# A change to a kernel

A Trainium2 kernel in Tile for eight cores. Each change is traced through the code before it is run; then its result is given, and at the end why.

## The inputs

From the reference program:

~~~python
D_MODEL = 2048
BATCH = 1
SEQ = 256
DEPTH = 1
D_CONV = 512
N_CONV_GROUPS = 4
D_ATT = 1024
N_HEADS = 8
HEAD_DIM = 128
D_CFM = 512
N_CFM_GROUPS = 4
D_MIX = D_CONV + D_ATT + D_CFM
D_IN = 3 * D_CONV + 3 * D_ATT + 2 * D_CFM
SHORT_CONV_W = 3
CFM_CONV_W = 31
MOBA_BLOCK = 256
MOBA_TOPK = 3
Q_CHUNK = 64
N_GROUPS = 4
EXPERTS_PER_GROUP = 8
N_EXPERTS = N_GROUPS * EXPERTS_PER_GROUP
TOPK_IN_GROUP = 2
D_EXPERT = 512
ROW_BLOCK = 128
EPS = 1e-6
NEG = -1e30
kernel_name = 'hymba_parallel_conv_moba_conformer_hmoe'
_drawn_inputs = setup_float32
def setup_float32(seed: int = 0) -> dict:
    key = jax.random.key(0)
    ks = jax.random.split(key, 20)
    L, D = DEPTH, D_MODEL
    def nrm(k, shape, scale):
        return jax.random.normal(k, shape, jnp.float32) * scale
    return {
        'x': nrm(ks[0], (BATCH, SEQ, D), 1.0),
        'norm1_g': 1.0 + nrm(ks[1], (L, D), 0.01),
        'w_in': nrm(ks[2], (L, D, D_IN), D ** -0.5),
        'conv_a_w': nrm(ks[3], (L, SHORT_CONV_W, D_CONV), SHORT_CONV_W ** -0.5),
        'conv_c_w': nrm(ks[4], (L, CFM_CONV_W, D_CFM), CFM_CONV_W ** -0.5),
        'conv_c_b': nrm(ks[5], (L, D_CFM), 0.01),
        'ln_c_g': 1.0 + nrm(ks[6], (L, D_CFM), 0.01),
        'ln_c_b': nrm(ks[7], (L, D_CFM), 0.01),
        'w_out': nrm(ks[8], (L, D_MIX, D), D_MIX ** -0.5),
        'norm2_g': 1.0 + nrm(ks[9], (L, D), 0.01),
        'router_g_w': nrm(ks[10], (L, D, N_GROUPS), D ** -0.5),
        'router_g_b': nrm(ks[11], (L, N_GROUPS), 0.01),
        'router_e_w': nrm(ks[12], (L, D, N_EXPERTS), D ** -0.5),
        'router_e_b': nrm(ks[13], (L, N_EXPERTS), 0.01),
        'w_gate': nrm(ks[14], (L, N_EXPERTS, D, D_EXPERT), D ** -0.5),
        'w_up': nrm(ks[15], (L, N_EXPERTS, D, D_EXPERT), D ** -0.5),
        'w_down': nrm(ks[16], (L, N_EXPERTS, D_EXPERT, D), D_EXPERT ** -0.5),
        'final_g': 1.0 + nrm(ks[17], (D,), 0.01),
    }
def setup_float32(seed=0):
    import zlib
    import numpy as np
    out = dict(_drawn_inputs(seed))
    spreads = {}
    factors = {'norm1_g': 2.909,
     'conv_c_b': 3.441,
     'ln_c_g': 14.004,
     'ln_c_b': 49.054,
     'norm2_g': 3.218,
     'router_g_b': 8.883,
     'router_e_b': 19.693,
     'final_g': 180.779}
    for name, (base, spread) in spreads.items():
        noise = np.random.default_rng([zlib.crc32(name.encode()), seed]).standard_normal(out[name].shape)
        drawn = base * np.exp(spread * noise) if base else spread * noise
        out[name] = __import__('jax').numpy.asarray(drawn.astype(out[name].dtype))
    for name, factor in factors.items():
        out[name] = (out[name] * factor).astype(out[name].dtype)
    return out
def setup_inputs():
    return {k: jnp.asarray(v).astype(jnp.bfloat16) for k, v in setup_float32(0).items()}
~~~

## The kernel

This version passes the check below. Parts that the changes do not touch are left out, as marked.

~~~python
import numpy as np
import concourse.bass as bass
from concourse import mybir
from concourse.libnrt import PhysicalAddress, get_dma_mask_from_physical, logical_to_physical_core_id
BF = mybir.dt.bfloat16
F16 = mybir.dt.float16
F32 = mybir.dt.float32
ALU = mybir.AluOpType
ACTF = mybir.ActivationFunctionType
AX = mybir.AxisListType
AXES = ("core_a", "core_b", "hbm")
EPS = 1e-6
C = 64
C0 = 64
NE = 4
NB = 3
def input_shard_spec():
    return {
        "conv_a_w": (None, None, AXES),
        "conv_c_w": (None, None, AXES),
        "conv_c_b": (None, AXES),
        "ln_c_g": (None, AXES),
        "ln_c_b": (None, AXES),
        "w_out": (None, None, AXES),
        "router_g_w": (None, AXES, None),
        "router_e_w": (None, AXES, None),
        "w_gate": (None, AXES, None, None),
        "w_up": (None, AXES, None, None),
        "w_down": (None, AXES, None, None),
    }
def _core_of_rank(arm, rank):
    phys = logical_to_physical_core_id(arm.logical - arm.logical % 8 + rank, arm.node_id_4)
    return PhysicalAddress.from_phys(phys), get_dma_mask_from_physical(arm.pa.phys, phys)
def _consts(nc):
    p = np.arange(128)
    grp = (p[:, None] // 4 == p[None, :] // 4).astype(np.float32) / 2048
    slope = np.zeros((8, 128, 2), np.float32)
    for r in range(8):
        slope[r, :, 0] = 2.0 ** (-(r + 1))
        slope[r, :, 1] = 32 * r
    return (
        nc.inline_tensor(grp.astype(np.float32), name="ktab_f"),
        nc.inline_tensor(slope.reshape(1024, 2), name="ktab_slope"),
    )
def kernel(tc, ins, outs):
    nc = tc.nc
    out = outs[0][0]
    tab_f, tab_slope = _consts(nc)
    sy, act, dve, pool_e, pe = nc.sync, nc.scalar, nc.vector, nc.gpsimd, nc.tensor
    stream = []
    def load(out_ap, in_ap, units=10):
        i = sy.dma_start(out=out_ap, in_=in_ap)
        size = 1
        for d in out_ap.shape:
            size *= d
        total = size = -(-size // 65536)
        for prev, psize in reversed(stream):
            total += psize
            if total > units:
                tc.add_manual_dep(
                    i.ins,
                    prev.ins.name,
                    mybir.DependencyInfo(mybir.DependencyClass.Sync, mybir.DependencyReason.DATA),
                    reason="stream depth",
                )
                break
        stream.append((i, size))
    with (
        tc.sbuf_pool(name="const", bufs=1) as cst,
        tc.sbuf_pool(name="wts", bufs=1) as wp,
    ):
        st_lg = cst.tile([128, 2, 37], F32, name="lg")
        xn_all = cst.tile([128, 2, 8, 256], BF, name="xn_all")
        identb = cst.tile([128, 128], BF, name="identb")
        tri = cst.tile([128, 128], BF, name="tri")
        sel = cst.tile([128, 16], BF, name="sel")
        iota_all = cst.tile([128, C], BF, name="iota_all")
        iota = cst.tile([128, C], BF, name="iota")
        identf = cst.tile([128, 128], F32, name="identf")
        grpf = cst.tile([128, 128], F32, name="grpf")
        own = cst.tile([128, 2, 32], BF, name="own")
        slope = cst.tile([128, 2], F32, name="slope")
        gT2 = cst.tile([128, 16], F32, name="gT2")
        rbias = cst.tile([128, 36], BF, name="rbias")
        gf = cst.tile([128, 512], BF, name="gf")
        onesb = cst.tile([128, 128], BF, name="onesb")
        onesf = cst.tile([128, 128], F32, name="onesf")
        x_sb = wp.tile([128, 2, 2048], BF, name="x_sb", tag="Xg0")
        xv = ins["x"][0].rearrange("(c p) d -> p c d", p=128)
        w12 = wp.tile([128, 16, 256], BF, name="w12", tag="Xg3")
        win = ins["w_in"][0].rearrange("(k p) c -> p k c", p=128)
        def load_x(q):
            load(x_sb[:, :, 512 * q : 512 * q + 512], xv[:, :, 512 * q : 512 * q + 512])
        def load_w12(q):
            load(w12[:, 4 * q : 4 * q + 4], win[:, 4 * q : 4 * q + 4, bass.ds(sec_sp, 256)])
        load_x(0)
        load_x(1)
        load_x(2)
        pid_sp = sy.partition_id()
        par_sp, duo_sp = pid_sp % 2, pid_sp // 2
        sec_sp = par_sp * 512 + duo_sp % 2 * 4096 + pid_sp // 4 * 256 + 512
        load_w12(0)
        load_x(3)
        load_w12(1)
        load_w12(2)
        load_w12(3)
        pid_dve = dve.partition_id()
        par_dve = pid_dve % 2
        par_pe = pe.partition_id() % 2
        pid_pool = pool_e.partition_id()
        epst = cst.tile([128, 1], F32, name="epst")
        act.preload_act_table_set("natural_log_exp_and_others")
        pool_e.memset(onesb[:], 1.0)
        pool_e.affine_select(out=identb[:], in_=onesb[:], pattern=[[-1, 128]], compare_op=ALU.is_equal, fill=0.0, base=0, channel_multiplier=1)
        pool_e.memset(epst[:], EPS)
        def rsqrt(dst, src, scale, part=slice(0, 128)):
            act.activation(dst, src, ACTF.Ln, bias=epst[part], scale=scale)
            act.activation(dst, dst, ACTF.Exp, scale=-0.5)
        pool_e.memset(onesf[:], 1.0)
        pool_e.tensor_copy(identf[:], identb[:])
        def load_expert(e, slot, depth=10, nk=2):
            gs = ins["w_gate"][0, e].rearrange("(p k) f -> p k f", p=128)
            us = ins["w_up"][0, e].rearrange("(p k) f -> p k f", p=128)
            ds_ = ins["w_down"][0, e].rearrange("(k p) f -> p k f", p=128)
            gt, dt_ = [], []
            for q in range(4):
                g = wp.tile([128, 2, 4, 512], BF, name="wgu", tag=f"{slot}g{q}")
                gt.append(g)
                for s in range(0, 4, nk):
                    k0 = 4 * q + s
                    load(g[:, 0, s : s + nk, :], gs[:, k0 : k0 + nk], depth)
                    load(g[:, 1, s : s + nk, :], us[:, k0 : k0 + nk], depth)
            for q in range(4):
                d = wp.tile([128, 4, 512], BF, name="wd", tag=f"{slot}d{q}")
                dt_.append(d)
                for s in range(0, 4, nk):
                    if e == 3 and q == 3:
                        load(d[:, :, 128 * s : 128 * s + 256], ds_[:, :, 512 * q + 128 * s : 512 * q + 128 * s + 256])
                    else:
                        load(d[:, s : s + nk], ds_[:, s : s + nk, 512 * q : 512 * q + 512], depth)
            return gt, dt_
        with tc.sbuf_pool(name="pa", bufs=1) as pa, tc.psum_pool(name="psd", bufs=1) as pd, tc.psum_pool(name="psa", bufs=7) as psp:
            def bank():
                return psp.tile([128, 512], F32, name="bk", tag="bk")
            def bankb():
                return psp.tile([128, 1024], BF, name="bkb", tag="bk")
            ln_src = pa.tile([1, 512], F32, name="ln_src")
            ln_dst = pa.tile([8, 512], F32, name="ln_dst")
            ac_src = pa.tile([128, 2, 256], BF, name="ac_src")
            ac_dst = pa.tile([128, 8, 2, 256], BF, name="ac_dst")
            yb_src = pa.tile([128, 256], F16, name="yb_src")
            yb_dst = pa.tile([128, 8, 256], F16, name="yb_dst")
            st_src = pa.tile([128, 2, 37], F32, name="st_src")
            st_dst = pa.tile([128, 8, 2, 37], F32, name="st_dst")
            xn_src = pa.tile([128, 2, 256], BF, name="xn_src")
            kvq = pa.tile([128, 3, 256], F32, name="kvq")
            t12 = pa.tile([128, 2, 256], F32, name="t12")
            cc_ctx = tc.collective(
                replica_groups=[list(range(8))],
                shared_outs=[ln_dst[:], ac_dst[:], yb_dst[:], st_dst[:], xn_all[:], kvq[:], t12[:]],
                sems=8,
            )
            cc = cc_ctx.__enter__()
            s_ln, s_ya, s_yb, s_st, s_xn, s_yc, s_pr, s_qd = cc.sems
            gv = pa.tile([16, 128], BF, name="gv")
            act.dma_start(out=gv[:], in_=ins["norm1_g"][0].rearrange("(k p) -> k p", p=128))
            wq = wp.tile([128, 8, 256], BF, name="wq", tag="Xd0")
            wx = [wp.tile([128, 8, 256], BF, name="wx_", tag=f"Xd{1 + h}") for h in range(2)]
            wb = wp.tile([128, 16, 64], BF, name="wb", tag="Xd3")
            for dst, off, wid in (
                (wb[:], 0, 64),
                (None, 2560, 256),
                (wq, 1536, 256),
            ):
                if off == 2560:
                    sy.dma_start(out=slope[:], in_=tab_slope[bass.ds(pid_sp * 128, 128), :])
                for h in range(2):
                    if off == 2560:
                        for g in range(0, 8, 4):
                            load(wx[h][:, g : g + 4], win[:, 8 * h + g : 8 * h + g + 4, bass.ds(par_sp * 1024 + duo_sp * 256 + off, 256)])
                    elif off == 1536:
                        for g in range(4 * h, 4 * h + 4, 2):
                            load(wq[:, g : g + 2], win[:, bass.ds(par_sp * 8 + g, 2), bass.ds(duo_sp * 256 + off, 256)])
                    else:
                        load(dst[:, 8 * h : 8 * h + 8], win[:, 8 * h : 8 * h + 8, bass.ds(pid_sp * wid + off, wid)])
            cw = pa.tile([31, 128], BF, name="cw")
            dve.memset(cw[:], 0.0)
            pool_e.dma_start(out=cw[28:31, 0:64], in_=ins["conv_a_w"][0])
            pool_e.dma_start(out=cw[:, 64:128], in_=ins["conv_c_w"][0])
            cvec = pa.tile([128, 3], BF, name="cvec")
            dve.memset(cvec[:], 0.0)
            for i, n in enumerate(("conv_c_b", "ln_c_g", "ln_c_b")):
                pool_e.dma_start(out=cvec[64:128, i : i + 1], in_=ins[n][0].rearrange("(p o) -> p o", o=1))
            rwa = pa.tile([128, 2, 4], BF, name="rwa")
            rwb = pa.tile([128, 2, 32], BF, name="rwb")
            pool_e.dma_start(out=rwa[:], in_=ins["router_g_w"][0].rearrange("(p m) e -> p m e", p=128))
            pool_e.dma_start(out=rwb[:], in_=ins["router_e_w"][0].rearrange("(p m) e -> p m e", p=128))
            rrow = pa.tile([1, 36], BF, name="rrow")
            pool_e.dma_start(out=rrow[:, 0:4], in_=ins["router_g_b"][0:1, :])
            pool_e.dma_start(out=rrow[:, 4:36], in_=ins["router_e_b"][0:1, :])
            g2l = pa.tile([128, 18], BF, name="g2l")
            pool_e.dma_start(
                out=g2l[:, 0:2],
                in_=ins["norm2_g"][0, bass.ds(pid_pool * 256, 256)].rearrange("(p m) -> p m", p=128),
            )
            pool_e.dma_start(out=g2l[:, 2:18], in_=ins["norm2_g"][0].rearrange("(p k) -> p k", p=128))
            gT = pa.tile([128, 16], F32, name="gT")
            cwT = pa.tile([128, 31], F32, name="cwT")
            cvf = pa.tile([128, 5], F32, name="cvf")
            R = pa.tile([128, 256], F32, name="R")
            hi = wp.tile([128, 16, 256], BF, name="hi", tag="Xg1")
            lo = wp.tile([128, 16, 256], BF, name="lo", tag="Xg2")
            scr = wp.tile([128, 2048], BF, name="scr", tag="Bd3")
            scr2 = wp.tile([128, 2048], BF, name="scr2", tag="Bd2")
            bias = pa.tile([128, 2, 256], F32, name="bias")
            g2f = pa.tile([128, 2], F32, name="g2f")
            rwg = pa.tile([128, 2, 36], F32, name="rwg")
            xl = pa.tile([128, 2, 256], BF, name="xl")
            xl_flat = xl[:].rearrange("p a b -> p (a b)")
            wac = pa.tile([128, 8, 256], BF, name="wac")
            wyb = pa.tile([128, 8, 256], BF, name="wyb")
            wo = ins["w_out"][0]
            for h in range(2):
                load(wac[0:64, 4 * h : 4 * h + 4], wo[256 * h : 256 * h + 256].rearrange("(r p) c -> p r c", p=64), 7)
                load(wac[64:128, 4 * h : 4 * h + 4], wo[1536 + 256 * h : 1792 + 256 * h].rearrange("(r p) c -> p r c", p=64), 7)
            for h in range(4):
                load(wyb[:, 2 * h : 2 * h + 2], wo[512 + 256 * h : 768 + 256 * h].rearrange("(r p) c -> p r c", p=128), 7)
            eA = load_expert(0, "A", 7, 1)
            def fpa(name, w=256):
                return pa.tile([128, w], F32, name=name)
            ms = tc.manual_schedule(engines={mybir.EngineType.PE, mybir.EngineType.Activation, mybir.EngineType.DVE, mybir.EngineType.Pool})
            ms.__enter__()
            cbuf = wp.tile([128, 4, 256], F32, name="cbuf", tag="Bd1")
            zbuf = wp.tile([128, 1024], F32, name="zbuf", tag="Bd0")
            zp, dr = zbuf[:, 0:286], zbuf[:, 512:768]
            pT = pa.tile([128, 2, 256], F32, name="pT")
            pool_e.memset(zp[:, 0:30], 0.0)
            pool_e.memset(pT[:, 1, 0:128], 0.0)
            pool_e.tensor_copy(cvf[:, 0:3], cvec[:])
            pool_e.tensor_scalar(cvf[:, 3:5], cvec[:, 1:3], -1.0, None, ALU.mult)
            pool_e.tensor_copy(g2f[:], g2l[:, 0:2])
            pool_e.tensor_copy(gT2[:], g2l[:, 2:18])
            for m in range(2):
                pool_e.tensor_scalar(rwg[:, m, 0:4], rwa[:, m], g2f[:, m : m + 1], None, ALU.mult)
                pool_e.tensor_scalar(rwg[:, m, 4:36], rwb[:, m], g2f[:, m : m + 1], None, ALU.mult)
            dps = pd.tile([128, 512], F32, name="dps")
            def warm(n):
                for _ in range(n):
                    pe.matmul(dps[:, 0:128], onesb[:], onesb[:], start=True, stop=True)
            def warm512(n):
                for _ in range(n):
                    pe.matmul(dps[:], onesb[:], xl_flat, start=True, stop=True)
            warm(20)
            gps = bankb()
            pe.transpose(gps[:, 0:16], gv[:], identb[0:16, 0:16])
            dve.tensor_copy(gT[:], gps[:, 0:16])
            dve.tensor_reduce(sel[:], identb[:].rearrange("p (b a) -> p a b", a=16), AX.X, ALU.max)
            p1 = bank()
            def xpose(k):
                xt = bankb()
                for c in range(2):
                    pe.transpose(xt[:, c * 128 : c * 128 + 128], x_sb[:, c, 128 * k : 128 * k + 128], identb[:])
                act.activation(hi[:, k], xt[:, 0:256], ACTF.Copy, scale=gT[:, k : k + 1])
                dve.scalar_tensor_tensor(lo[:, k], xt[:, 0:256], gT[:, k : k + 1], hi[:, k], ALU.mult, ALU.subtract)
            def pstep(ps, w, k, mcols=128):
                pe.matmul(ps[0:mcols, 0:256], w[:, k], hi[:, k], start=(k == 0), stop=False)
                pe.matmul(ps[0:mcols, 0:256], w[:, k], lo[:, k], start=False, stop=(k == 15))
            p2 = bank()
            ss = pa.tile([128, 2, 4], F32, name="ss")
            rstd = pa.tile([128, 2], F32, name="rstd")
            rstdq = pa.tile([128, 2], F32, name="rstdq")
            def square(q):
                cols = slice(512 * q, 512 * q + 512)
                act.activation(scr[:, cols], x_sb[:, 0, cols], ACTF.Square, accum_out=ss[:, 0, q : q + 1])
                dve.scalar_tensor_tensor(scr2[:, cols], x_sb[:, 1, cols], 1.0, x_sb[:, 1, cols], ALU.mult, ALU.mult, accum_out=ss[:, 1, q : q + 1])
            LAG = 5
            for k in range(16 + LAG):
                if k < 16:
                    xpose(k)
                if k in (7, 10, 13, 15):
                    square((7, 10, 13, 15).index(k))
                if k >= LAG:
                    pstep(p1, w12[:, :, 0:128], k - LAG)
                    pstep(p2, w12[:, :, 128:256], k - LAG)
            dve.tensor_reduce(rstd[:], ss[:], AX.X, ALU.add)
            rsqrt(rstd[:], rstd[:], 1.0 / 2048)
            for c in range(2):
                dve.tensor_scalar(dr[:, 128 * c : 128 * c + 128], identf[:], rstd[:, c : c + 1], None, ALU.mult)
            half = cbuf[:, 2:4]
            act.copy(half[:, 0], p1[:, 0:256])
            dve.tensor_copy(half[:, 1], p2[:, 0:256])
            act.preload_act_table_set("sigmoid_and_others")
            dve.tensor_scalar(rstdq[:], rstd[:], 128.0**-0.5, None, ALU.mult)
            dve.tensor_copy(xl[:], x_sb[:, :, bass.ds(pid_dve * 256, 256)])
            for arm in tc.SwitchCoreId([mybir.EngineType.Pool], n=128):
                rank = arm.logical % 8
                i, base = rank % 4, rank - rank % 4
                mine = t12[64 * (i // 2) : 64 * (i // 2) + 64, i % 2]
                for j in range(4):
                    part = half[64 * (j % 2) : 64 * (j % 2) + 64, j // 2]
                    if j != i:
                        dst, mask = _core_of_rank(arm, base + j)
                        cc.remote_dma(mine, part, remote_sem=s_qd, pid=dst.pnc, routing_id=dst.rid, dma_engine_mask=mask)
                pool_e.tensor_copy(mine, half[64 * (i % 2) : 64 * (i % 2) + 64, i // 2])
            cc.wait_inc(s_qd, 48, acquire=[t12[:]])
            rps = bank()
# ... lines 307 to 325 left out
            qbuf = wp.tile([128, 4, 256], F32, name="qbuf", tag="Bd3")
            pair_src, qT, vT = qbuf[:, 0:2], qbuf[:, 2], qbuf[:, 3]
            px = {}
            pq = {}
            def q_part(who, col, ks):
                for k in ks:
                    for i, t in enumerate((hi, lo)):
                        pe.matmul(pq[who][:, 0:256], wq[:, k, bass.ds(col, 128)], t[:, bass.ds(par_pe * 8 + k, 1)], start=(k + i == 0), stop=(k + i == 8))
# ... lines 334 to 342 left out
            v = pa.tile([128, 2, 128], F32, name="v")
            sc = [bank(), bank()]
            def value(c):
                pv = bank()
                pe.transpose(pv[:, 0:128], vT[:, 128 * c : 128 * c + 128], identf[:])
                return pv
# ... lines 349 to 351 left out
            sm = pa.tile([128, 2, 256], F32, name="sm")
            mx = pa.tile([128, 2, 3], F32, name="mx")
            ND = 20
# ... lines 355 to 389 left out
            xnT = pa.tile([128, 2, 256], F32, name="xnT")
# ... lines 391 to 406 left out
            def bstep(k):
                pe.matmul(p3[0:64, 0:256], wb[:, k], hi[:, k], start=(k == 0), stop=(k == 15))
                pe.matmul(p3[64:128, 0:256], wb[:, k], lo[:, k], start=(k == 0), stop=(k == 15))
# ... lines 410 to 466 left out
            for m in range(2):
                for r in range(8):
                    pe.matmul(xps[m][:, 0:256], wyb[:, r, bass.DynSlice(m, 128, step=2)], yb_dst[:, r], start=False, stop=False, skip_group_check=True)
            warm512(12)
            for m in range(2):
                for r in range(8):
                    for hl in range(2):
                        pe.matmul(xps[m][:, 0:256], wac[:, r, bass.DynSlice(m, 128, step=2)], ac_dst[:, r, hl], start=False, stop=(r == 7 and hl == 1), skip_group_check=True)
                if m == 0:
                    act.copy(xnT[:, m], xps[m][:, 0:256])
# ... lines 477 to 497 left out
        with (
            tc.sbuf_pool(name="pb", bufs=1) as pb,
            tc.psum_pool(name="psf", bufs=1) as psf,
            tc.psum_pool(name="psg", bufs=1) as psg,
            tc.psum_pool(name="psb", bufs=5) as psp,
        ):
            def bank():
                return psp.tile([128, 512], F32, name="bk", tag="bk")
            def bankb():
                return psp.tile([128, 1024], BF, name="bkb", tag="bk")
            eX = load_expert(2, "X")
            eC = load_expert(3, "A")
            load(grpf[:], tab_f[:])
            load(gf[:], ins["final_g"].rearrange("(o j f) -> o j f", o=1, j=4).to_broadcast([32, 4, 512]))
            experts = [eA, eB, eX, eC]
            order = {mybir.EngineType.PE, mybir.EngineType.Activation, mybir.EngineType.DVE}
# ... lines 514 to 516 left out
            rstd2 = cst.tile([128, 2], F32, name="rstd2")
# ... lines 518 to 520 left out
            gm = cst.tile([128, 2, 1], F32, name="gm")
            dve.tensor_reduce(gm[:], lg[:, :, 0:4], AX.X, ALU.max)
            eg = cst.tile([128, 2, 4], F32, name="eg")
            dve.tensor_tensor(eg[:], lg[:, :, 0:4], gm[:].to_broadcast([128, 2, 4]), ALU.subtract)
            pen = cst.tile([128, 2, 4], F32, name="pen")
            dve.tensor_scalar(pen[:], eg[:], 0.0, -1e30, ALU.is_lt, ALU.mult)
            act.activation(eg[:], eg[:], ACTF.Exp)
            le = cst.tile([128, 2, 32], F32, name="le")
            mx8 = cst.tile([128, 2, 8], F32, name="mx8")
# ... lines 530 to 537 left out
            lel = cst.tile([128, 2, NE], F32, name="lel")
            dve.tensor_copy(lel[:], le[:, :, bass.ds(pid_dve * NE, NE)])
            m1 = cst.tile([128, 2, NE], F32, name="m1")
            m2 = cst.tile([128, 2, NE], F32, name="m2")
            A = cst.tile([128, 2, NE], F32, name="A")
            Ab = cst.tile([128, 2, NE], BF, name="Ab")
            G = cst.tile([128, 2, NE], F32, name="G")
# ... lines 545 to 554 left out
            pos = cst.tile([128, 2, NE], F32, name="pos")
# ... lines 556 to 558 left out
            P = pb.tile([128, 2, NE, C], BF, name="P")
            GPd = pb.tile([128, 2, 3, 2, C], BF, name="GPd")
# ... lines 561 to 566 left out
            def gates():
                pg = cst.tile([128, 2, 1], F32, name="pg")
                dve.tensor_reduce(pg[:], eg[:], AX.X, ALU.add)
                e2 = cst.tile([128, 2, 1], F32, name="e2")
                dve.tensor_tensor(e2[:], mx8[:, :, 1:2], mx8[:, :, 0:1], ALU.subtract)
                act.activation(e2[:], e2[:], ACTF.Exp)
                gg = cst.tile([128, 2, 2], F32, name="gg")
# ... lines 574 to 579 left out
                cmax = cst.tile([128, 1], F32, name="cmax")
                cint = cst.tile([128, 1], mybir.dt.int32, name="cint")
                pos_x = cst.tile([128, 2, NB, NE], F32, name="pos_x")
                g_x = cst.tile([128, 2, NB, NE], F32, name="g_x")
# ... lines 584 to 589 left out
            h2T = pb.tile([128, 16, NE, C], BF, name="h2T")
            xnf = xn_all[:].rearrange("p c r f -> p c (r f)")
            fin = psf.tile([128, 512], F32, name="fin")
            fin2 = psf.tile([128, 512], F32, name="fin2")
# ... lines 594 to 598 left out
                        xnf[:, c, 512 * j : 512 * j + 512],
                        start=(c == 0),
                        stop=True,
                        tile_position=(0, 32 * j),
                        skip_group_check=True,
                    )
            xown = pb.tile([128, 512], BF, name="xown")
            for k in range(16):
                if k == 6:
                    gates()
                hp_ = bank()
                for c in range(2):
                    pe.matmul(hp_[:, 0 : NE * C], xnf[:, c, bass.DynSlice(k, 128, step=16)], P[:, c].rearrange("p e s -> p (e s)"), start=(c == 0), stop=(c == 1))
                dst = h2T[:, k].rearrange("p e s -> p (e s)")
                if k % 2 == 0 or k == 9:
                    act.activation(dst, hp_[:, 0 : NE * C], ACTF.Copy, scale=gT2[:, k : k + 1])
                else:
                    dve.tensor_scalar(dst, hp_[:, 0 : NE * C], gT2[:, k : k + 1], None, ALU.mult)
            act.copy(xown[:], fin[:])
            G, cint, pos_x, g_x = gate_tiles
            for c in range(2):
                for e in range(2):
                    pool_e.tensor_scalar(GPd[:, c, 0, e], iota[:], pos[:, c, e : e + 1], G[:, c, e : e + 1], ALU.is_equal, ALU.mult)
                for e in range(2, NE):
                    pool_e.tensor_scalar(GPd[:, c, e - 1], iota[:, None, :].to_broadcast([128, 2, C]), pos[:, c, e : e + 1], G[:, c, e : e + 1], ALU.is_equal, ALU.mult)
            gpt = pb.tile([128, 3, 256], BF, name="gpt")
            ms.__exit__(None, None, None)
            ms = tc.manual_schedule(engines=order)
            ms.__enter__()
            def by_owner(ap, order):
                return ap.rearrange(f"p {order} -> p c s a", c=2, s=8, a=16)
            y01 = pb.tile([128, 4, 512], BF, name="y01")
            y_sb = pb.tile([128, 2, 4, 256], BF, name="y_sb")
            def gate(gu, tag="hT0"):
                sg = pb.tile([128, 256], F32, name="sg")
                sl = act.activation(sg[:], gu[:, 0:256], ACTF.Silu)
                hb = pb.tile([128, 256], BF, name="hb", tag="b" + tag)
                dve.tensor_tensor(hb[:], sg[:], gu[:, 256:512], ALU.mult)
                return hb, sl, tag
            def turn(hb_):
                hb, sl, tag = hb_
                ht = bankb()
                for fi in range(2):
                    pe.transpose(ht[:, 128 * fi : 128 * fi + 128], hb[:, 128 * fi : 128 * fi + 128], identb[:])
                hT = pb.tile([128, 2, 2, C], BF, name="hT", tag=tag)
                dve.tensor_copy(hT[:].rearrange("p a b s -> p (a b s)"), ht[:, 0:256])
                return hT, sl
            def activate(gu, tag="hT0"):
                return turn(gate(gu, tag))
            def gu_step(gu, lhs, rhs, k):
                for h in range(2):
                    pe.matmul(gu[64 * h : 64 * h + 64, :], lhs, rhs[:, :, 256 * h : 256 * h + 256], start=(k == 0), stop=(k == 15))
            def gate_up_mm(e, gu=None, ks=range(16)):
                wgt, _ = experts[e]
                gu = gu or bank()
                for k in ks:
                    gu_step(gu, h2T[:, k, e], wgt[k // 4][:, :, k % 4], k)
                return gu
            def down(w, hT, dst, i):
                yp = bank()
                for f in range(4):
                    h, fi = f // 2, f % 2
                    for dh in range(2):
                        pe.matmul(yp[64 * dh : 64 * dh + 64, 0:256], hT[:, fi, h], w[:, f, 256 * dh : 256 * dh + 256], start=(f == 0), stop=(f == 3))
                if i % 2:
                    act.copy(dst, yp[:, 0:256])
                else:
                    dve.tensor_copy(dst, yp[:, 0:256])
            hb0 = gate(gate_up_mm(0, psg.tile([128, 512], F32, name="gu0", tag="g")))
            gu1 = gate_up_mm(1, ks=range(0, 8))
            gps2 = bankb()
            for e in range(3):
                for c in range(2):
                    pe.transpose(gps2[:, e * 256 + c * 128 : e * 256 + c * 128 + 128], GPd[:, c, e].rearrange("p u s -> p (u s)"), identb[:])
            for e in range(3):
                act.copy(by_owner(gpt[:, e], "(c s a)"), by_owner(gps2[:, 256 * e : 256 * e + 256], "(s c a)"))
            gate_up_mm(1, gu1, range(8, 16))
            hTs = [turn(hb0)[0]]
            hb1 = gate(gu1, "hT1")
            gu2 = gate_up_mm(2, ks=range(0, 8))
            hTs.append(turn(hb1)[0])
            for q in range(4):
                yp = bank()
                for f in range(4):
                    h, fi = f // 2, f % 2
                    for e in range(2):
                        pe.matmul(yp[64 * e : 64 * e + 64, :], hTs[e][:, fi, h], experts[e][1][q][:, f], start=(f == 0), stop=(f == 3))
                if q % 2:
                    act.copy(y01[:, q], yp[:])
                else:
                    dve.tensor_copy(y01[:, q], yp[:])
            gate_up_mm(2, gu2, range(8, 16))
            hb2 = gate(gu2, "hT1")
            sel4 = pb.tile([128, 4, 2, 128], BF, name="sel4")
            pool_e.memset(sel4[:], 0.0)
            for j in range(4):
                for c in range(2):
                    pool_e.tensor_copy(sel4[:, j, c, 64 * c : 64 * c + 64].rearrange("p (i j) -> p i j", j=4)[:, :, j], sel[:])
            perm = pb.tile([128, 128], BF, name="perm")
            pool_e.tensor_copy(perm[:].rearrange("p (i j) -> p j i", j=4), identb[:].rearrange("p (j i) -> p j i", j=4))
            extra = wp.tile([128, 2, 2048], BF, name="extra", tag="Bg3")
            pool_e.memset(extra[:], 0.0)
            ms.__exit__(None, None, None)
            load_max = nc.values_load(cint[0:1, 0:1], min_val=0, max_val=256, skip_runtime_bounds_check_because="a count of 256 tokens")
            with tc.If(load_max > C0, preferred_fallthrough_block=False):
                with tc.For_i(0, NB, 1) as b, tc.For_i(0, NE, 1) as e:
                    i = b * NE + e
                    sel_x = pb.tile([128, 2, 2], F32, name="sel_x")
                    dve.tensor_copy(sel_x[:, :, 0:1], pos_x[:].rearrange("p c b e -> p c (b e)")[:, :, bass.ds(i, 1)])
                    dve.tensor_copy(sel_x[:, :, 1:2], g_x[:].rearrange("p c b e -> p c (b e)")[:, :, bass.ds(i, 1)])
                    px = pb.tile([128, 2, C], BF, name="px")
                    gx = pb.tile([128, 2, 2, C], BF, name="gx")
                    for c in range(2):
                        dve.tensor_scalar(px[:, c], iota_all[:], sel_x[:, c, 0:1], rstd2[:, c : c + 1], ALU.is_equal, ALU.mult)
                        dve.tensor_scalar(
                            gx[:, c], iota_all[:, None, :].to_broadcast([128, 2, C]), sel_x[:, c, 0:1], sel_x[:, c, 1:2], ALU.is_equal, ALU.mult
                        )
                    gxt = pb.tile([128, 256], BF, name="gxt")
                    gxp = bankb()
                    for c in range(2):
                        pe.transpose(gxp[:, 128 * c : 128 * c + 128], gx[:, c].rearrange("p u s -> p (u s)"), identb[:])
                    act.copy(by_owner(gxt[:], "(c s a)"), by_owner(gxp[:, 0:256], "(s c a)"))
                    gs = ins["w_gate"][0, bass.ds(e, 1)].rearrange("o (p k) f -> p (o k) f", p=128)
                    us = ins["w_up"][0, bass.ds(e, 1)].rearrange("o (p k) f -> p (o k) f", p=128)
                    ds_ = ins["w_down"][0, bass.ds(e, 1)].rearrange("o (k p) f -> p (o k) f", p=128)
                    hz = pb.tile([128, 512], BF, name="hz")
                    dve.memset(hz[:], 0.0)
                    gu = bank()
                    pe.matmul(gu[:], hz[:, 0:128], hz[:], start=True, stop=True, skip_group_check=True)
                    with tc.For_i(0, 8, 1) as k2:
                        wx = wp.tile([128, 2, 2, 512], BF, name="wx", tag="Bd0")
                        pool_e.dma_start(out=wx[:, :, 0, :], in_=gs[:, bass.ds(k2 * 2, 2)])
                        pool_e.dma_start(out=wx[:, :, 1, :], in_=us[:, bass.ds(k2 * 2, 2)])
                        gsel = pb.tile([128, 2], F32, name="gsel")
                        dve.tensor_copy(gsel[:], gT2[:, bass.ds(k2 * 2, 2)])
                        hx = pb.tile([128, 2, C], BF, name="hx")
                        for kk in range(2):
                            hp_ = bank()
                            for c in range(2):
                                pe.matmul(hp_[:, 0:C], xnf[:, c, bass.DynSlice(k2 * 2 + kk, 128, step=16)], px[:, c], start=(c == 0), stop=(c == 1))
                            dve.tensor_scalar(hx[:, kk], hp_[:, 0:C], gsel[:, kk : kk + 1], None, ALU.mult)
                        for kk in range(2):
                            for h in range(2):
                                pe.matmul(
                                    gu[64 * h : 64 * h + 64, :], hx[:, kk], wx[:, kk, :, 256 * h : 256 * h + 256], start=False, stop=True, skip_group_check=True
                                )
                    hT, _ = activate(gu)
                    with tc.For_i(0, 4, 1) as qx:
                        dx = wp.tile([128, 4, 512], BF, name="dx", tag="Bd2")
                        pool_e.dma_start(out=dx[:], in_=ds_[:, :, bass.ds(qx * 512, 512)])
                        yx = pb.tile([128, 256], BF, name="yx")
                        down(dx, hT, yx[:], 1)
                        xb = [bank(), bank()]
                        for c in range(2):
                            for dh in range(2):
                                hs = slice(64 * dh, 64 * dh + 64)
                                pe.matmul(
                                    xb[dh][:, 256 * c : 256 * c + 256],
                                    gxt[hs, 128 * c : 128 * c + 128],
                                    yx[hs],
                                    start=(c == 0),
                                    stop=True,
                                    skip_group_check=True,
                                )
                        for dh in range(2):
                            o = extra[:, :, bass.ds(qx * 512 + 256 * dh, 256)]
                            dve.tensor_tensor(o, xb[dh][:].rearrange("p (c f) -> p c f", c=2), o, ALU.add)
            ms = tc.manual_schedule(engines=order)
            ms.__enter__()
            def scatter01(banks, q):
                for c in range(2):
                    for dh in range(2):
                        pe.matmul(
                            banks[dh][:, 256 * c : 256 * c + 256],
                            gpt[:, 0, 128 * c : 128 * c + 128],
                            y01[:, q, 256 * dh : 256 * dh + 256],
                            start=(c == 0),
                            stop=True,
                            skip_group_check=True,
                        )
            def scatter(banks, e, q, off, w, first):
                for c in range(2):
                    for dh in range(2):
                        hs = slice(64 * dh, 64 * dh + 64)
                        pe.matmul(
                            banks[dh][:, w * c : w * c + w],
                            gpt[hs, e - 1, 128 * c : 128 * c + 128],
                            y_sb[hs, e - 2, q, off : off + w],
                            start=(first[dh] and c == 0),
                            stop=True,
                            skip_group_check=True,
                        )
            gu3 = psg.tile([128, 512], F32, name="gu3", tag="g")
            accs = [[bank(), bank()]]
            scatter01(accs[0], 0)
            hT2, _ = turn(hb2)
            def evac(q):
                scatter(accs[q], 2, q, 0, 256, (False, False))
                for dh in range(2):
                    o = extra[:, :, 512 * q + 256 * dh : 512 * q + 256 * dh + 256]
                    dve.tensor_tensor(o, accs[q][dh][:].rearrange("p (c f) -> p c f", c=2), o, ALU.add)
            down(experts[2][1][0], hT2, y_sb[:, 0, 0], 1)
            accs.append([bank(), bank()])
            scatter01(accs[1], 1)
            evac(0)
            down(experts[2][1][1], hT2, y_sb[:, 0, 1], 1)
            gate_up_mm(3, gu3, range(0, 4))
            evac(1)
            for q in (2, 3):
                accs.append([bank(), bank()])
                scatter01(accs[q], q)
                down(experts[2][1][q], hT2, y_sb[:, 0, q], 1)
                gate_up_mm(3, gu3, range(4 * q - 4, 4 * q))
                evac(q)
            ms.__exit__(None, None, None)
            rs_dst = wp.tile([128, 4, 2, 512], BF, name="rs_dst", tag="Bg0")
            rs_src = wp.tile([128, 4, 2, 512], BF, name="rs_src", tag="Bg1")
            fall = wp.tile([128, 8, 512], BF, name="fall", tag="Bg2")
            fo = pb.tile([128, 512], BF, name="fo")
            pool_e.memset(fall[:], 0.0)
            with tc.collective(
                replica_groups=[list(range(8))],
                shared_outs=[rs_dst[:], fall[:]],
                sems=13,
            ) as cc:
                f1 = pb.tile([128, 2], F32, name="f1")
                ms = tc.manual_schedule(engines=order)
                ms.__enter__()
                gu = gate_up_mm(3, gu3, range(12, 16))
                fs = pb.tile([128, 512], BF, name="fs")
                fg = pb.tile([128, 512], F32, name="fg")
                pieces = [(q, 0, 512) for q in range(3)] + [(3, 0, 256), (3, 256, 256)]
                def start3(i):
                    q, off, wid = pieces[i]
                    w = wid // 2
                    col = 512 * q + off
                    acc = [bank(), bank()]
                    if i >= 1:
                        pe.matmul(acc[0][:, 0 : 2 * w], identb[:], extra[:, :, col : col + w], start=True, stop=True, skip_group_check=True)
                    return acc
                def down3(i, acc):
                    q, off, wid = pieces[i]
                    w = wid // 2
                    wd = experts[3][1][q]
                    yp = bank() if i % 2 else psg.tile([128, 512], F32, name="yp3", tag="g")
                    for f in range(4):
                        h, fi = f // 2, f % 2
                        for dh in range(2):
                            pe.matmul(
                                yp[64 * dh : 64 * dh + 64, 0:w], hT[:, fi, h], wd[:, f, off + w * dh : off + w * dh + w], start=(f == 0), stop=(f == 3)
                            )
                    act.copy(y_sb[:, 1, q, off // 2 : off // 2 + w], yp[:, 0:w])
                def view(t, i):
                    q, off, wid = pieces[i]
                    return t[:, q].rearrange("p c f -> p (c f)")[:, 2 * off : 2 * off + 2 * wid].rearrange("p (c f) -> p c f", c=2)
                def fold(i):
                    j, off, wid = pieces[i]
                    dst = view(rs_dst, i)
                    for h in range(off // 256, (off + wid) // 256):
                        for c in range(2):
                            pe.matmul(
                                halves[h], sel4[:, j, c], dst[:, c, 256 * h - off : 256 * h - off + 256], start=False, stop=True, skip_group_check=True
                            )
                accs = [start3(0), start3(1)]
                def warm(n):
                    for _ in range(n):
                        pe.matmul(accs[0][0][:], onesb[:], xnf[:, 0, 0:512], start=True, stop=True, skip_group_check=True)
                hb3 = gate(gu)
                warm(1)
                hT, sl = turn(hb3)
# ... lines 869 to 873 left out
                tc.add_manual_dep(
# ... lines 875 to 907 left out
                r3 = pb.tile([128, 1], F32, name="r3")
# ... lines 909 to 926 left out
~~~

## The check

Each version is built for the chip and then run in the instruction-level simulator with its race detector on. The run must end, and the outputs must be finite and agree with the reference within bounds. A version can fail by a data race, a semaphore race, a deadlock, NaN or inf, wrong values, a read of memory that it has not written, or a refusal by the build. The simulator fills memory that was never written with NaN and refuses most reads of bytes that still belong to an earlier tile. Tile gives a tile its slot at its first write; tiles of one tag take their slots in the order in which the code first writes them, while other ready work may be reordered; a deadlock over slots is found when the kernel is built.

## Change 1, to the kernel above

~~~diff
--- before.py
+++ after.py
@@ -96,11 +96,11 @@
         load_x(0)
         load_x(1)
         load_x(2)
+        load_x(3)
         pid_sp = sy.partition_id()
         par_sp, duo_sp = pid_sp % 2, pid_sp // 2
         sec_sp = par_sp * 512 + duo_sp % 2 * 4096 + pid_sp // 4 * 256 + 512
         load_w12(0)
-        load_x(3)
         load_w12(1)
         load_w12(2)
         load_w12(3)
@@ -221,10 +221,10 @@
             wyb = pa.tile([128, 8, 256], BF, name="wyb")
             wo = ins["w_out"][0]
             for h in range(2):
-                load(wac[0:64, 4 * h : 4 * h + 4], wo[256 * h : 256 * h + 256].rearrange("(r p) c -> p r c", p=64), 7)
-                load(wac[64:128, 4 * h : 4 * h + 4], wo[1536 + 256 * h : 1792 + 256 * h].rearrange("(r p) c -> p r c", p=64), 7)
+                load(wac[0:64, 4 * h : 4 * h + 4], wo[256 * h : 256 * h + 256].rearrange("(r p) c -> p r c", p=64), 8)
+                load(wac[64:128, 4 * h : 4 * h + 4], wo[1536 + 256 * h : 1792 + 256 * h].rearrange("(r p) c -> p r c", p=64), 8)
             for h in range(4):
-                load(wyb[:, 2 * h : 2 * h + 2], wo[512 + 256 * h : 768 + 256 * h].rearrange("(r p) c -> p r c", p=128), 7)
+                load(wyb[:, 2 * h : 2 * h + 2], wo[512 + 256 * h : 768 + 256 * h].rearrange("(r p) c -> p r c", p=128), 8)
             eA = load_expert(0, "A", 7, 1)
             def fpa(name, w=256):
                 return pa.tile([128, w], F32, name=name)
@@ -675,7 +675,7 @@
             gate_up_mm(1, gu1, range(8, 16))
             hTs = [turn(hb0)[0]]
             hb1 = gate(gu1, "hT1")
-            gu2 = gate_up_mm(2, ks=range(0, 8))
+            gu2 = gate_up_mm(2, psg.tile([128, 512], F32, name="gu2", tag="g"), ks=range(0, 8))
             hTs.append(turn(hb1)[0])
             for q in range(4):
                 yp = bank()
@@ -687,8 +687,6 @@
                     act.copy(y01[:, q], yp[:])
                 else:
                     dve.tensor_copy(y01[:, q], yp[:])
-            gate_up_mm(2, gu2, range(8, 16))
-            hb2 = gate(gu2, "hT1")
             sel4 = pb.tile([128, 4, 2, 128], BF, name="sel4")
             pool_e.memset(sel4[:], 0.0)
             for j in range(4):
@@ -765,6 +763,8 @@
                             dve.tensor_tensor(o, xb[dh][:].rearrange("p (c f) -> p c f", c=2), o, ALU.add)
             ms = tc.manual_schedule(engines=order)
             ms.__enter__()
+            gate_up_mm(2, gu2, range(8, 16))
+            hb2 = gate(gu2, "hT1")
             def scatter01(banks, q):
                 for c in range(2):
                     for dh in range(2):
~~~

### Trace

1. The diff, hunk by hunk.
 - Hunk 1 issues `load_x(3)` before `pid_sp` and `load_w12(0)`. It touches `x_sb` (tag Xg0), `w12` (Xg3) and the list `stream`.
 - Hunk 2 raises the depth of the `wac` and `wyb` loads from 7 to 8.
 - Hunk 3 puts `gu2` in `psg`, tag "g", one slot, instead of a `psp` bank.
 - Hunks 4 and 5 move `gate_up_mm(2, gu2, range(8, 16))` and `hb2 = gate(gu2, "hT1")` from before the `tc.If` to the start of the next manual schedule. Tags "sg" and "bhT1" go with them.

2. Hunk 1: does `load` count differently? An x quarter is 128·2·512 = 131072 elements, 2 units; a w12 quarter is 128·4·256, also 2. New order: x0, x1, x2, x3, w0 total 10, so no dependency. For w1 the total passes 10 at x0 (12), so w1 waits on x0; w2 waits on x1, w3 on x2. Every wait names an earlier DMA. `load_x` uses no `sec_sp`, and `load_w12(0)` still follows its assignment. Destinations are disjoint slices, and the readers of `x_sb` are tracked by tile.

3. Hunk 2: a `wac` load is 64·4·256 = 65536 elements, 1 unit; a `wyb` load is 128·2·256, also 1. Depth 8 makes each wait on the same or an earlier DMA in the list. This throttle carries no data: readers of `wac` and `wyb` still depend on the tiles' own writes. No cycle can come from waiting on something older here: the `wx` and `wq` loads that are waited on write tiles that are the first of their tags.

4. Hunk 3, slot "g": the tenants in order of first write are `gu0`, `gu2`, `gu3`, then `yp3`. `gu0` is read by `gate`: Silu on ScalarE, `tensor_tensor` on VectorE into `hb0`. On TensorE, `turn(hb0)` precedes the first matmul of `gu2` and already needs `hb0`, so the slot frees without help from `gu2`.

5. Can `gu3` wait for ever? `gu3 = psg.tile(...)` is only a call; its first write is `gate_up_mm(3, gu3, range(0, 4))`, after `evac(0)`. In TensorE order, `gu2` k = 8..15 come first in the new schedule, then `scatter01(accs[0], 0)`, `turn(hb2)`, `down`, and later `gu3`. The gate of `gu2` needs only those matmuls plus free "sg" and "bhT1". The slot is therefore free when `gu3` asks, and the `yp3` tiles follow `gate(gu)` as before.

6. PSUM count: `fin`, `fin2`, one "g" and five "bk" make 8 banks. Does the open `gu2` starve the If? Within the If, `gu` is held while `hp_` or `gxp` come and go; later `yp` and two `xb` take three. All are `psp`, and `gu2` no longer sits there, so five suffice.

7. Is the half-finished sum safe across the If? k = 0 has `start=(k == 0)` on partitions 0..63 and 64..127; k = 7 leaves the group open; k = 8..15 have start False; k = 15 stops. The Trainium skill says a start clears written-bits only in its own 2 KiB bank and quadrants. The If's starts, including `pe.matmul(gu[:], hz...)`, land in `psp` banks, so the bits and data of `gu2` survive, taken or not taken.

8. Do the operands survive? k = 8..15 read `h2T[:, k, 2]` and `wgt[2]`, `wgt[3]` of `eX`, tags Xg2 and Xg3. The If writes tags Bd0, Bd2 and `extra` (Bg3), no X tag, and no printed later tile takes an X tag. `h2T` has no second writer.

9. Could the SP queue block? `eC` reuses the A tags, waiting on `gate_up_mm(0)` and the `y01` products, both still ahead of the If. The `eX` loads are issued before `eC`. Nothing SP issues before the If waits on the moved lines.

10. SBUF tags: the If's `activate(gu)` uses "sg", "bhT0" and "hT0". After it, `gate(gu2, "hT1")` takes "sg", whose last reader is the If's multiply, and "bhT1", last read by `turn(hb1)` before the If. `turn(hb2)` takes "hT1", last read by the `y01` products.

11. Names: the If rebinds `gu`, `hT`, `e`, `i`, `wx`, `px`; not `gu2` or `hb2`. `gate_up_mm` has its own `e`, and `experts[2]` is unchanged. `hb2` is assigned before `hT2, _ = turn(hb2)`. The gate's operands stay legal: VectorE reads one PSUM input, `gu`, and SBUF `sg`.

12. Weighing: no fault was found. The left-out lines (gates partly) do not mention these buffers in print. The riskiest access is the accumulation of `gu2` at k = 8 after the If; it is closed by its private `psg` slot and by `gu3` being first written after `hb2 = gate(gu2, "hT1")`. The forecast is a pass.

Verdict before the run: it passes the check (chance of passing: 91 in 100).

### Result

The version passed the check.

## Why change 1 passed

A near version deadlocked:

~~~text
concourse.bass_interp.DeadlockException: Deadlock detected!
Tile bkb_2048 (needed by I-2013, BassTileConditionalBlock from kernel.py::701) is waiting for a slot of tag 'bk' of pool 'psb' (bufs=5); only 1 of that tag's slots is held (by bk_1929), but this control-flow block can't start until as many are free as its body uses.
If the tiles on a line above must be live at the same time, raise bufs= for their tag or give some of them another tag.
Core 0, ins I-2147, InstActivation from kernel.py::634 deadlocked waiting for instruction I-2087, InstActivation from kernel.py::634 to start in instruction I-2147
[cut]
~~~

From that version to this one:

~~~diff
--- before.py
+++ after.py
@@ -676,5 +676,5 @@
             hTs = [turn(hb0)[0]]
             hb1 = gate(gu1, "hT1")
-            gu2 = gate_up_mm(2, ks=range(0, 8))
+            gu2 = gate_up_mm(2, psg.tile([128, 512], F32, name="gu2", tag="g"), ks=range(0, 8))
             hTs.append(turn(hb1)[0])
             for q in range(4):
~~~

The risky place is `tc.If(load_max > C0, ...)`. `gu2` is half accumulated when that block begins, and its remaining users, `gate_up_mm(2, gu2, range(8, 16))` and `hb2 = gate(gu2, "hT1")`, now stand after the block. Whatever slot `gu2` holds cannot be freed until the block is over.

The line that keeps this right is `gu2 = gate_up_mm(2, psg.tile([128, 512], F32, name="gu2", tag="g"), ks=range(0, 8))`. Tag "g" is not used in the If body. Its previous tenant `gu0` is finished, and `gu3` is first written after the gate of `gu2`.

The near version let `gu = gu or bank()` take a slot of tag 'bk'. Its message gives the deciding rule: 1 of the 5 slots of 'bk' is held, by bk_1929 (`gu2`: the one line that differs moves only that tile out of 'bk', and the deadlock is gone), and the block "can't start until as many are free as its body uses". Four free slots are too few, so the body must count for five. The block waited for the slot, and the slot waited for code behind the block. The two InstActivation that the message names are likely Silu calls in `gate`. The passing kernel before the change was protected because both lines stood before the If.

On a chip. No chip run of this version is shown, and a pass in the simulator leaves that open.

The trace in hindsight. The forecast was right. Step 6 decided it: it asked whether the open `gu2` starves the If and closed that with the private "g" slot. Step 5 closed the other half, that `gu3` and `gu2` share one slot without a cycle. The counts hold: `w12` quarters wait on x0, x1 and x2, the `wac` and `wyb` loads are 1 unit each, and PSUM has 2 + 1 + 5 = 8 banks. One detail of step 6 is false: `gxp` has its first write before `gu` has its own, so `gu` is not yet held when `gxp` comes; the finding that five slots suffice does not turn on it. 

Step 6 argued from tiles live at once; the message asks for all the slots that the body uses to be free at entry, and five free slots meet both. Step 12 named the accumulation as riskiest, while the near run failed on the slot. Step 5's words on `yp3` rest on calls left out. The pass leaves no slot doubt open.

To carry over. When a PSUM tile's last use is moved behind a Tile `If`, check that its tag is not one whose slots the block's body needs: by the message, the block starts only when as many slots of that tag are free as its body uses.
